# A change to a kernel

A Trainium2 kernel in Tile. Each change is traced through the code before it is run; then its result is given, and at the end why.

## The inputs

From the reference program:

~~~python
D_MODEL = 1024
BATCH = 1
SEQ = 1024
DEPTH = 1
M_HEADS = 4
M_QK = 128
M_V = 256
M_CHUNK = 128
A_HEADS = 8
A_DH = 64
A_DV = 2 * A_DH
Q_BLOCK = 128
ROPE_THETA = 10000.0
D_FF = 2816
CONV_W = 3
EPS = 1e-6
M_QK_W = M_HEADS * M_QK
M_V_W = M_HEADS * M_V
N_GATE = 4 * M_HEADS
A_QK_W = A_HEADS * 2 * A_DH
A_V_W = A_HEADS * A_DV
SPLITS = (M_QK_W, M_QK_W, M_V_W, M_V_W, N_GATE, A_QK_W, A_QK_W, A_V_W, D_MODEL, D_MODEL)
D_IN = sum(SPLITS)
kernel_name = "hybrid_mlstm_diffattn_convffn_encoder"
_first_inputs = setup_inputs
_narrow_inputs = setup_inputs
~~~

The reference program's inputs, by name, type and shape:

~~~text
x: float32 [1, 1024, 1024]
norm1: float32 [1, 1024]
w_in: float32 [1, 1024, 8208]
gate_bias: float32 [1, 16]
m_out_norm: float32 [1, 1024]
q_norm: float32 [1, 64]
k_norm: float32 [1, 64]
lam_q1: float32 [1, 64]
lam_k1: float32 [1, 64]
lam_q2: float32 [1, 64]
lam_k2: float32 [1, 64]
a_out_norm: float32 [1, 128]
p_a: float32 [1, 1024, 1024]
p_b: float32 [1, 1024, 1024]
w_o: float32 [1, 1024, 1024]
norm2: float32 [1, 1024]
w_up: float32 [1, 1024, 5632]
conv_w: float32 [1, 3, 1, 5632]
conv_b: float32 [1, 5632]
w_down: float32 [1, 2816, 1024]
~~~

## The kernel

This version passes the check below. Parts that the changes do not touch are left out, as marked.

~~~python
from contextlib import ExitStack
import numpy as np
import concourse.bass as bass
import concourse.tile as tile
from concourse import mybir
from concourse.masks import make_identity
from concourse._compat import with_exitstack
F32 = mybir.dt.float32
F32R = mybir.dt.float32r
AF = mybir.ActivationFunctionType
ALU = mybir.AluOpType
AX = mybir.AxisListType
PSUM = bass.MemoryType.PSUM
DRAM = bass.MemoryType.DRAM
P = 128
S = 1024
D = 1024
KT = D // P
NB = S // P
MH, MQK, MV = 4, 128, 256
AH, DH, DV = 8, 64, 128
# ... lines 22 to 25 left out
O_MQ, O_MK, O_MV, O_MO, O_MG = 0, 512, 1024, 2048, 3072
O_AQ, O_AK, O_AV, O_GA, O_GB = 3088, 4112, 5136, 6160, 7184
NEG = -1.0e30
def bc(ap, shape):
    return ap.broadcast_to(shape)
class Kern:
    def __init__(self, nc, tc, ctx, I):
        self.nc, self.tc, self.I = nc, tc, I
        self.wp = ctx.enter_context(tc.tile_pool(name="wp", bufs=1))
        self.cp = ctx.enter_context(tc.tile_pool(name="cp", bufs=1))
        self.ps_b = ctx.enter_context(tc.tile_pool(name="ps_b", bufs=2, space=PSUM))
        self.ps_s = ctx.enter_context(tc.tile_pool(name="ps_s", bufs=4, space=PSUM))
        self.dr = ctx.enter_context(tc.tile_pool(name="dr", bufs=1, space=DRAM))
        self.n = 0
    def nm(self, s):
        self.n += 1
        return f"{s}_{self.n}"
    def big(self, dt=F32):
        return self.ps_b.tile([P, 1024], dt, tag="big", name=self.nm("big"))
    def small(self, dt=F32):
        return self.ps_s.tile([P, 512], dt, tag="sm", name=self.nm("sm"))
    def split(self, hi, lo, src, lo_eng=None):
        self.nc.scalar.copy(hi, src)
        (lo_eng or self.nc.vector).tensor_tensor(lo, src, hi.bitcast(F32), op=ALU.subtract)
    def wgran(self, loads, lo_eng=None):
        nc = self.nc
        raw = self.wp.tile([P, 1024], F32, tag="wraw", bufs=2, name=self.nm("wraw"))
        for view, src in loads:
            nc.sync.dma_start(view(raw), src)
        hi = self.wp.tile([P, 1024], F32R, tag="whi", bufs=3, name=self.nm("whi"))
        lo = self.wp.tile([P, 1024], F32R, tag="wlo", bufs=3, name=self.nm("wlo"))
        self.split(hi, lo, raw, lo_eng)
        return hi, lo
    def load_w(self, srcs, lo_eng=None):
        gr = []
        for g in range(2):
            loads, off = [], 0
            for s in srcs:
                n = s.shape[-1]
                loads.append((
                    lambda r, o=off, n=n: r.rearrange("p (k c) -> p k c", k=4)[:, :, o:o + n],
                    s[g * 512:(g + 1) * 512].rearrange("(k p) c -> p k c", p=P)))
                off += n
            hi, lo = self.wgran(loads, lo_eng)
            gr.append((hi.rearrange("p (k c) -> p k c", k=4), lo.rearrange("p (k c) -> p k c", k=4)))
        return lambda k: (gr[k // 4][0][:, k % 4], gr[k // 4][1][:, k % 4])
    def mm3(self, ps, a, b, start, stop):
        mm = self.nc.tensor.matmul
        mm(ps, a[0], b[0], start=start, stop=False)
        mm(ps, a[0], b[1], start=False, stop=False)
        mm(ps, a[1], b[0], start=False, stop=stop)
    def proj_cm(self, ps, w, c0, x, half):
        t = slice(half * 512, half * 512 + 512)
        for k in range(KT):
            wh, wl = w(k)
            self.mm3(ps, (wh[:, c0:c0 + P], wl[:, c0:c0 + P]),
                     (x[0][k][:, t], x[1][k][:, t]), k == 0, k == KT - 1)
    def proj_tm(self, ps, w, x, blk):
        t = slice(blk * P, blk * P + P)
        for k in range(KT):
            self.mm3(ps, (x[0][k][:, t], x[1][k][:, t]), w(k), k == 0, k == KT - 1)
def rstd_pow(K, out, ss, n, scr, width):
    K.nc.vector.tensor_scalar(scr, ss, 1.0 / n, EPS, op0=ALU.mult, op1=ALU.add)
    K.nc.gpsimd.tensor_tensor(out, scr, K.mhalf[:scr.shape[0], :width], op=ALU.pow)
def norm_transpose(K, xb, xT, gain, tmp, g4):
    nc = K.nc
    for half in range(2):
        xs = []
        for b4 in range(4):
            blk = half * 4 + b4
            x = xb(blk)
            ss = tmp.tile([P, 2], F32, tag="nss", bufs=4, name=K.nm("nss"))
            o = g4("nxs")
            nc.scalar.activation(o, x, AF.Square, accum_out=ss[:, 0:1])
            r = tmp.tile([P, 1], F32, tag="nr", bufs=4, name=K.nm("nr"))
            rstd_pow(K, r, ss[:, 0:1], D, ss[:, 1:2], 1)
            nc.vector.tensor_scalar(o, x, r, None, op0=ALU.mult)
            xs.append(o)
        for k in range(KT):
            ps = K.small()
            for b4 in range(4):
                nc.tensor.transpose(ps[:, b4 * P:(b4 + 1) * P], xs[b4][:, k * P:(k + 1) * P], K.ident)
            t = slice(half * 512, half * 512 + 512)
# ... lines 109 to 115 stand in the diff
    R = 36
    with tc.tile_pool(name="ml", bufs=1) as mp:
        def row(tag="rA", bufs=None):
            return mp.tile([R, 1024], F32, tag="r4", bufs=9, name=K.nm("row"))
        def c8(name):
            return mp.tile([R, 8], F32, tag=name, name=name)
        mom = K.cp.tile([P, 8], F32, tag="mom", name="mom")
        nc.sync.dma_start(mom, I["m_out_norm"][0].rearrange("(k p) -> p k", p=P))
        V.tensor_scalar(mom, mom, 0.5, None, op0=ALU.mult)
        graw = mp.tile([P, 8, 16], F32, tag="graw", name="graw")
        nc.sync.dma_start(graw, w_in[:, O_MG:O_MG + 16].rearrange("(k p) c -> p k c", p=P))
        gwh = K.wp.tile([P, 8, P], F32R, tag="whi", bufs=3, name="gwh")
        gwl = K.wp.tile([P, 8, P], F32R, tag="wlo", bufs=3, name="gwl")
        G.memset(gwh.bitcast(F32), 0.0)
        G.memset(gwl.bitcast(F32), 0.0)
        rb = mp.tile([R, 2], F32, tag="rb", name="rb")
        V.memset(rb, 0.0)
        for j, (src, dst) in enumerate(((0, 0), (8, 32), (4, 64), (12, 96))):
            A.copy(gwh[:, :, dst:dst + 4], graw[:, :, src:src + 4])
            V.tensor_tensor(gwl[:, :, dst:dst + 4], graw[:, :, src:src + 4],
                            gwh[:, :, dst:dst + 4].bitcast(F32), op=ALU.subtract)
            p0 = dst % 64
            nc.sync.dma_start(rb[p0:p0 + 4, j // 2:j // 2 + 1],
                              gate_bias[src:src + 4].rearrange("(p o) -> p o", o=1))
        gi, gf = row(), row()
        for half in range(2):
            ps = K.small()
            K.proj_cm(ps, lambda k: (gwh[:, k], gwl[:, k]), 0, xn, half)
            t = slice(half * 512, half * 512 + 512)
            A.activation(gi[:, t], ps[0:R], AF.Identity, bias=rb[:, 0:1])
            A.activation(gf[:, t], ps[64:64 + R], AF.Identity, bias=rb[:, 1:2])
        def ch(r):
            return r.rearrange("p (c l) -> p c l", l=P)
        FW, BW = slice(0, 4), slice(32, 36)
        rst, rneg = row(), row()
        G.memset(rst, 1.0)
        G.memset(rneg, 0.0)
        for rows, pos in ((FW, 0), (BW, P - 1)):
            G.memset(ch(rst)[rows, :, pos:pos + 1], 0.0)
            G.memset(ch(rneg)[rows, :, pos:pos + 1], NEG)
        e = row()
        A.activation(e, gf, AF.Abs)
        A.activation(e, e, AF.Exp, scale=-1.0)
        A.activation(e, e, AF.Ln, bias=1.0)
        V.scalar_tensor_tensor(gf, gf, 0.0, e, op0=ALU.min, op1=ALU.subtract)
        b, M = row(), row()
        G.memset(b, 0.0)
        G.memset(M, 0.0)
        g, me, mn, mpv, ml = c8("g8"), c8("me8"), c8("mn8"), c8("mp8"), c8("ml8")
        for t_ in (g, me, mn, mpv):
            G.memset(t_, 0.0)
        def scan(dst, a_, b_, rows, n, rev, op0, op1, init):
            s = slice(n - 1, None, -1) if rev else slice(0, n)
            V.tensor_tensor_scan(dst[rows, s], a_[rows, s], b_[rows, s], init, op0=op0, op1=op1)
        for rows, rev in ((FW, False), (BW, True)):
            scan(b, rst, gf, rows, 1024, rev, ALU.mult, ALU.add, 0.0)
        V.tensor_tensor(gi, gi, b, op=ALU.subtract)
        c = gi
        for rows, rev in ((FW, False), (BW, True)):
            scan(M, rneg, c, rows, 1024, rev, ALU.add, ALU.max, NEG)
# ... lines 176 to 178 left out
        V.tensor_tensor(ml, g, me, op=ALU.add)
        for rows, rev in ((FW, False), (BW, True)):
            scan(mn, g, ml, rows, 8, rev, ALU.add, ALU.max, 0.0)
# ... lines 182 to 184 left out
        V.tensor_tensor(gm, g, mn, op=ALU.subtract)
        V.tensor_tensor(a1, gm, mpv, op=ALU.add)
# ... lines 187 to 190 left out
        V.tensor_tensor(ch(nu), ch(M), b8(mpv), op=ALU.max)
# ... lines 192 to 198 left out
        V.tensor_tensor(ch(iw), b8(mpv), ch(nu), op=ALU.subtract)
        A.activation(iw, iw, AF.Exp)
        G.dma_start(iw_d, iw)
        V.tensor_tensor(e2, b, nu, op=ALU.add)
        A.activation(e2, e2, AF.Exp, scale=-1.0)
        V.tensor_tensor(ch(e1), ch(c), b8(gm), op=ALU.add)
        A.activation(e1, e1, AF.Exp)
        cols = []
        for nme, r_ in (("cT", c), ("e1T", e1), ("e2T", e2)):
# ... lines 208 to 210 left out
            t_ = mp.tile([P, 8, R], F32, tag=nme, name=nme)
# ... lines 212 to 215 left out
        for d in range(2):
            src = a1_d[32 * d:32 * d + 4, :].rearrange("r c -> (r c)").rearrange("(o n) -> o n", o=1)
            G.dma_start(a1b[:, d, :], bc(src, [P, 32]))
        def project(h):
# ... lines 220 to 228 left out
            for half in range(2):
                ps = K.small()
                for j in range(4):
                    c_ = half * 4 + j
                    T.transpose(ps[:, j * P:(j + 1) * P], kT[:, c_ * P:(c_ + 1) * P], K.ident)
                A.copy(kt[:, half * 4:half * 4 + 4, :].rearrange("p c d -> p (c d)"), ps)
            wv = K.load_w([w_in[:, O_MV + h * MV:O_MV + (h + 1) * MV]])
# ... lines 236 to 252 left out
        def core(h, qT, kT, kt, va):
            st = K.big()
            for j in range(8):
                t = slice(j * P, (j + 1) * P)
                T.matmul(st[:, t], kT[:, t], qT[:, t], start=True, stop=True)
            dirs = []
            for d in range(2):
                rr = 32 * d + h
                pm = mp.tile([P, 1024], F32, tag="r4", bufs=9, name=K.nm("pm"))
                G.dma_start(pm, bc(u_d[rr:rr + 1, :], [P, 1024]))
                for j in range(8):
                    t = slice(j * P, (j + 1) * P)
                    A.activation(pm[:, t], pm[:, t], AF.Exp, bias=cT[:, j, rr:rr + 1])
                sg = 1 if d == 0 else -1
                G.affine_select(ch(pm), ch(pm), pattern=[[0, 8], [sg, P]], compare_op=ALU.is_ge,
                                fill=0.0, base=0, channel_multiplier=-sg)
                V.tensor_tensor(pm, st, pm, op=ALU.mult)
                qs = mp.tile([P, 1024], F32, tag="r4", bufs=9, name=K.nm("qs"))
                G.dma_start(qs, bc(iw_d[rr:rr + 1, :], [P, 1024]))
                G.tensor_tensor(qs, qT, qs, op=ALU.mult)
                kw = mp.tile([P, 8, P], F32, tag="r4", bufs=9, name=K.nm("kw"))
                V.tensor_tensor(kw, kt, bc(e1T[:, :, rr:rr + 1], [P, 8, P]), op=ALU.mult)
                dirs.append([pm, qs, kw, None])
            hs = mp.tile([P, 8, MV], F32, tag="hs", bufs=1, name=K.nm("hs"))
            for i in range(8):
                for d in range(2):
                    rr = 32 * d + h
                    pm, qs, kw, C = dirs[d]
                    j = i if d == 0 else 7 - i
                    t = slice(j * P, (j + 1) * P)
                    nps = K.small()
                    T.matmul(nps[:, :MV + 1], pm[:, t], va[:, j, :], start=True, stop=i == 0)
                    if i > 0:
                        T.matmul(nps[:, :MV + 1], qs[:, t], C, start=False, stop=True)
                    if i < 7:
                        kv = K.small()
                        T.matmul(kv[:, :MV + 1], kw[:, j, :], va[:, j, :], start=True, stop=True)
                        Cn = mp.tile([P, MV + 1], F32, tag="C", bufs=4, name=K.nm("C"))
                        if i == 0:
                            V.tensor_copy(Cn, kv[:, :MV + 1])
                        else:
                            V.scalar_tensor_tensor(Cn, C, a1b[:, d, h * 8 + j:h * 8 + j + 1], kv[:, :MV + 1],
                                                   op0=ALU.mult, op1=ALU.add)
                        dirs[d][3] = Cn
                    dn = mp.tile([P, 2], F32, tag="dn", bufs=4, name=K.nm("dn"))
                    V.tensor_scalar(dn[:, 0:1], nps[:, MV:MV + 1], -1.0, e2T[:, j, rr:rr + 1], op0=ALU.mult, op1=ALU.max)
                    V.tensor_tensor(dn[:, 0:1], dn[:, 0:1], nps[:, MV:MV + 1], op=ALU.max)
                    V.reciprocal(dn[:, 1:2], dn[:, 0:1])
                    if i < 4:
                        A.activation(hs[:, j, :], nps[:, :MV], AF.Copy, scale=dn[:, 1:2])
                    else:
                        V.scalar_tensor_tensor(hs[:, j, :], nps[:, :MV], dn[:, 1:2], hs[:, j, :],
                                               op0=ALU.mult, op1=ALU.add)
            ss = mp.tile([P, 16], F32, tag="mss", bufs=2, name=K.nm("mss"))
            junk = mp.tile([P, MV], F32, tag="mjunk", bufs=1, name=K.nm("mjunk"))
            for j in range(8):
                A.activation(junk, hs[:, j, :], AF.Square, accum_out=ss[:, j:j + 1])
            r8 = mp.tile([P, 8], F32, tag="mr8", bufs=2, name=K.nm("mr8"))
            rstd_pow(K, r8, ss[:, 0:8], MV, ss[:, 8:16], 8)
            for j in range(8):
                V.tensor_scalar(hs[:, j, :], hs[:, j, :], r8[:, j:j + 1], None, op0=ALU.mult)
            return hs
        def finish(h, hs, t1):
            for cb in range(2):
                for half in range(2):
                    t = slice(half * 512, half * 512 + 512)
                    ps = K.small()
                    for j in range(4):
                        T.transpose(ps[:, j * P:(j + 1) * P], hs[:, half * 4 + j, cb * P:(cb + 1) * P], K.ident)
                    V.tensor_scalar(t1[:, cb, t], t1[:, cb, t], 1.0, mom[:, 2 * h + cb:2 * h + cb + 1],
# ... lines 323 to 340 stand in the diff
            t1 = ogate(h)
# ... lines 342 to 350 stand in the diff
    with tc.tile_pool(name="at", bufs=1) as ap:
# ... lines 352 to 358 stand in the diff
        for j in range(2):
            V.tensor_tensor(lq[:, 2 * j, :], lq[:, 2 * j, :], lq[:, 2 * j + 1, :], op=ALU.mult)
            V.tensor_reduce(lam[:, j:j + 1], lq[:, 2 * j, :], op=ALU.add, axis=AX.X)
# ... lines 362 to 521 stand in the diff
    with tc.tile_pool(name="mf", bufs=1) as fp:
        def g4(name, dt=F32):
            return fp.tile([P, 1024], dt, tag="g4", bufs=43, name=K.nm(name))
        def h2(name):
            return [g4(name + "h", F32R) for _ in range(KT)], [g4(name + "l", F32R) for _ in range(KT)]
        def load_h(src, name):
            h = h2(name)
            for k in range(KT):
                raw = g4("hraw")
                nc.sync.dma_start(raw, src[k * P:(k + 1) * P, :])
                K.split(h[0][k], h[1][k], raw)
            return h
        ya = [None] * KT
        y = None
        for gidx, (src, pname) in enumerate(((ha_d, "p_a"), (hb_d, "p_b"))):
            hx = load_h(src, pname)
            if gidx == 1:
                y = h2("y")
            for cg in range(4):
                w = K.load_w([I[pname][0][:, cg * 256:cg * 256 + 256]])
                for cb in range(2):
                    m = cg * 2 + cb
                    tg = g4("tgl")
                    nc.sync.dma_start(tg, sig_d[gidx][m * P:(m + 1) * P, :])
                    if gidx == 0:
                        ya[m] = g4("ya")
                    for half in range(2):
                        t = slice(half * 512, half * 512 + 512)
                        ps = K.small()
                        K.proj_cm(ps, w, cb * P, hx, half)
                        if gidx == 0:
                            V.scalar_tensor_tensor(ya[m][:, t], tg[:, t], 1.0, ps, op0=ALU.add, op1=ALU.mult)
                        else:
                            V.scalar_tensor_tensor(tg[:, t], tg[:, t], 1.0, ps, op0=ALU.add, op1=ALU.mult)
                            V.tensor_tensor(tg[:, t], tg[:, t], ya[m][:, t], op=ALU.add)
                            K.split(y[0][m][:, t], y[1][m][:, t], tg[:, t])
        xv = I["x"][0]
        acc = []
        for blk in range(NB):
            a_ = g4("x1")
            nc.sync.dma_start(a_, xv[blk * P:(blk + 1) * P, :])
            acc.append(a_)
        for half in range(2):
            for cg in range(4):
                w = K.load_w([I["w_o"][0][:, cg * 256:cg * 256 + 256]])
                for bp in range(2):
                    ps = K.small()
                    for j in range(2):
                        K.proj_tm(ps[:, j * 256:(j + 1) * 256], w, y, half * 4 + bp * 2 + j)
                    for j in range(2):
                        a_ = acc[half * 4 + bp * 2 + j][:, cg * 256:cg * 256 + 256]
                        V.scalar_tensor_tensor(a_, ps[:, j * 256:(j + 1) * 256], 0.5, a_, op0=ALU.mult, op1=ALU.add)
        g2 = fp.tile([P, KT], F32, tag="g2", name="g2")
        nc.sync.dma_start(g2, I["norm2"][0].rearrange("(k p) -> p k", p=P))
        xn = h2("xn2")
        norm_transpose(K, lambda blk: acc[blk], xn, g2, fp, g4)
        ffn(K, fp, g4, acc, xn, out)
def ffn(K, fp, g4, acc, xn, out):
    nc, tc, I = K.nc, K.tc, K.I
    V, G, A, T = nc.vector, nc.gpsimd, nc.scalar, nc.tensor
    w_up, w_dn = I["w_up"][0], I["w_down"][0]
    cw = fp.tile([P, 3, 44], F32, tag="cw", name="cw")
    cb = fp.tile([P, 44], F32, tag="cb", name="cb")
    for t in range(3):
        nc.sync.dma_start(cw[:, t, :], I["conv_w"][0][t, 0].rearrange("(k p) -> p k", p=P))
    nc.sync.dma_start(cb, I["conv_b"][0].rearrange("(k p) -> p k", p=P))
    def conv(j, w, c0):
        u = K.big()
        for half in range(2):
            K.proj_cm(u[:, half * 512:half * 512 + 512], w, c0, xn, half)
        c = g4("cv")
        A.activation(c, u, AF.Identity, bias=cb[:, j:j + 1], scale=cw[:, 1, j:j + 1])
        V.scalar_tensor_tensor(c[:, 1:], u[:, :1023], cw[:, 0, j:j + 1], c[:, 1:], op0=ALU.mult, op1=ALU.add)
        V.scalar_tensor_tensor(c[:, :1023], u[:, 1:], cw[:, 2, j:j + 1], c[:, :1023], op0=ALU.mult, op1=ALU.add)
        return c
    def up(j):
        w = K.load_w([w_up[:, j * P:(j + 1) * P], w_up[:, DFF + j * P:DFF + (j + 1) * P]])
        g = conv(NFF + j, w, P)
        A.activation(g, g, AF.Gelu_apprx_tanh)
        a = conv(j, w, 0)
        V.tensor_tensor(a, a, g, op=ALU.mult)
        hh = g4("fhh", F32R)
        hl = g4("fhl", F32R)
        K.split(hh, hl, a)
        return hh, hl
    def down(j0, hs):
        ws = [K.wgran([(lambda r: r, w_dn[(j0 + i) * P:(j0 + i + 1) * P, :])]) for i in range(2)]
        last = j0 + 2 == NFF
        for blk in range(NB):
            t = slice(blk * P, (blk + 1) * P)
            for half in range(2):
                o = slice(half * 512, half * 512 + 512)
                ps = K.small()
                for i in range(2):
                    K.mm3(ps, (hs[i][0][:, t], hs[i][1][:, t]), (ws[i][0][:, o], ws[i][1][:, o]), i == 0, i == 1)
                V.tensor_tensor(acc[blk][:, o], acc[blk][:, o], ps, op=ALU.add)
            if last:
                nc.sync.dma_start(out[blk * P:(blk + 1) * P, :], acc[blk])
    prev = None
    for j in range(0, NFF, 2):
        hs = [up(j), up(j + 1)]
        if prev is not None:
            down(*prev)
        prev = (j, hs)
    down(*prev)
@with_exitstack
def encoder_block(ctx, tc, I, out):
    nc = tc.nc
    K = Kern(nc, tc, ctx, I)
    K.ident = K.cp.tile([P, P], F32, tag="ident", name="ident")
    make_identity(nc, K.ident)
    K.identr = K.cp.tile([P, P], F32R, tag="identr", name="identr")
    nc.scalar.copy(K.identr, K.ident)
    K.ones = K.cp.tile([P, P], F32, tag="ones", name="ones")
    nc.vector.memset(K.ones, 1.0)
    K.mhalf = K.cp.tile([P, 8], F32, tag="mhalf", name="mhalf")
    nc.vector.memset(K.mhalf, -0.5)
    g1 = K.cp.tile([P, KT], F32, tag="g1", name="g1")
    nc.sync.dma_start(g1, I["norm1"][0].rearrange("(k p) -> p k", p=P))
    ha_d = K.dr.tile([D, S], F32, tag="ha_d", name="ha_d")
    hb_d = K.dr.tile([D, S], F32, tag="hb_d", name="hb_d")
    sig_d = [K.dr.tile([D, S], F32, tag=f"sig{i}", name=f"sig{i}") for i in range(2)]
    xv = I["x"][0]
    stop = I.get("_stop")
    with tc.tile_pool(name="xp", bufs=1) as xp:
        xn = [[xp.tile([P, 1024], F32R, tag=f"xn{i}_{k}", name=f"xn{i}_{k}") for k in range(KT)] for i in range(2)]
        with tc.tile_pool(name="p0", bufs=1) as p0:
            def load_x(blk):
                t = p0.tile([P, 1024], F32, tag="x", bufs=4, name=K.nm("x"))
# ... lines 651 to 661 stand in the diff
    merge_ffn(K, ha_d, hb_d, sig_d, out)
_INS = ["x", "norm1", "w_in", "gate_bias", "m_out_norm", "q_norm", "k_norm", "lam_q1", "lam_k1", "lam_q2",
        "lam_k2", "a_out_norm", "p_a", "p_b", "w_o", "norm2", "w_up", "conv_w", "conv_b", "w_down"]
def rope_const():
# ... lines 666 to 672 stand in the diff
    nc = _bacc.Bacc("TRN2", target_bir_lowering=False, num_devices=1)
    arrays, I = {}, {}
    data = {n: np.ascontiguousarray(inputs[n]) for n in _INS}
    data["rope_cos"], data["rope_sin"] = rope_const()
    for name, a in data.items():
        arrays[f"in_{name}_dram"] = a
        I[name] = nc.dram_tensor(f"in_{name}_dram", a.shape, mybir.dt.from_np(a.dtype), kind="ExternalInput").ap()
    out = nc.dram_tensor("out_dram", (1, S, D), F32, kind="ExternalOutput").ap()
    with tile.TileContext(nc) as tc:
        encoder_block(tc, I, out[0])
    r = _run(nc, [arrays], core_ids=[0])
    return r.results[0]["out_dram"]
~~~

## The check

Each version is built for the chip and then run in the instruction-level simulator with its race detector on. The run must end, and the outputs must be finite and agree with the reference within bounds. A version can fail by a data race, a semaphore race, a deadlock, NaN or inf, wrong values, a read of memory that it has not written, or a refusal by the build. The simulator fills memory that was never written with NaN and refuses most reads of bytes that still belong to an earlier tile. Tile gives a tile its slot at its first write; tiles of one tag take their slots in the order in which the code first writes them, while other ready work may be reordered; a deadlock over slots is found when the kernel is built. The race detector takes semaphore waits and drains, with what follows from them, as order. Queue order serves between TensorE's matmuls and transposes, except in the row-tile case below; on another engine it does not order a compute instruction's write after an earlier compute instruction's read, whatever the distance. It also counts as data races, when nothing orders them, two engines on one PSUM bank and 32-partition quadrant, reads included; two matmuls from different row tiles of one tiling mode into one bank and quadrant; and two Pool instructions in which different Q7 cores both read or both write the same 16 partitions, the cores being counted from each operand's start partition. A wait on an engine's compute instruction covers its earlier compute instructions. Most reads of SBUF or PSUM bytes last written under another tensor's name are refused, padding included.

## Change 1, to the kernel above

~~~diff
--- before.py
+++ after.py
@@ -109,7 +109,7 @@
             nc.scalar.activation(xT[0][k][:, t], ps, AF.Copy, scale=gain[:, k:k + 1])
             nc.vector.scalar_tensor_tensor(xT[1][k][:, t], ps, gain[:, k:k + 1],
                                            xT[0][k][:, t].bitcast(F32), op0=ALU.mult, op1=ALU.subtract)
-def mlstm(K, xn, gate_bias, ha_d, sig_d):
+def mlstm(K, xn, gate_bias, ha_d):
     nc, tc, I = K.nc, K.tc, K.I
     w_in = I["w_in"][0]
     V, G, A, T = nc.vector, nc.gpsimd, nc.scalar, nc.tensor
@@ -323,18 +323,6 @@
                                     op0=ALU.add, op1=ALU.mult)
                     V.tensor_tensor(t1[:, cb, t], t1[:, cb, t], ps, op=ALU.mult)
                 nc.sync.dma_start(ha_d[(2 * h + cb) * P:(2 * h + cb + 1) * P, :], t1[:, cb, :])
-        def gates(gidx):
-            off = (O_GA, O_GB)[gidx]
-            for cg in range(4):
-                w = K.load_w([w_in[:, off + cg * 256:off + cg * 256 + 256]])
-                for cb in range(2):
-                    tg = mp.tile([P, 1024], F32, tag="tg", bufs=2, name=K.nm("tg"))
-                    for half in range(2):
-                        ps = K.small()
-                        K.proj_cm(ps, w, cb * P, xn, half)
-                        A.activation(tg[:, half * 512:half * 512 + 512], ps, AF.Tanh, scale=0.5)
-                    m = cg * 2 + cb
-                    nc.sync.dma_start(sig_d[gidx][m * P:(m + 1) * P, :], tg)
         cur = project(0)
         for h in range(MH):
             hs = core(h, *cur)
@@ -342,9 +330,7 @@
             if h + 1 < MH:
                 cur = project(h + 1)
             finish(h, hs, t1)
-        for gidx in range(2):
-            gates(gidx)
-def attention(K, xn, hb_d):
+def attention(K, xn, hb_d, sig_d):
     nc, tc, I = K.nc, K.tc, K.I
     w_in = I["w_in"][0]
     V, G, A, T = nc.vector, nc.gpsimd, nc.scalar, nc.tensor
@@ -352,7 +338,7 @@
         aon = ap.tile([P, 1], F32, tag="aon", name="aon")
         nc.sync.dma_start(aon, I["a_out_norm"][0].rearrange("(p o) -> p o", o=1))
         V.tensor_scalar(aon, aon, 1.0 - LAM_INIT, None, op0=ALU.mult)
-        lq = ap.tile([P, 4, DH], F32, tag="lq", name="lq")
+        lq = ap.tile([P, 4, DH], F32, tag="gq", name="lq")
         for j, nme in enumerate(("lam_q1", "lam_k1", "lam_q2", "lam_k2")):
             nc.sync.dma_start(lq[:, j, :], bc(I[nme], [P, DH]))
         lam = ap.tile([P, 4], F32, tag="lam", name="lam")
@@ -362,160 +348,233 @@
         A.activation(lam[:, 0:2], lam[:, 0:2], AF.Exp)
         V.tensor_tensor(lam[:, 2:3], lam[:, 1:2], lam[:, 0:1], op=ALU.subtract)
         V.tensor_scalar(lam[:, 2:3], lam[:, 2:3], -LAM_INIT, None, op0=ALU.add)
-        TA = ap.tile([P, 8, 2, DH], F32, tag="TA", name="TA")
-        TB = ap.tile([P, 8, 2, DH], F32, tag="TB", name="TB")
-        cs = ap.tile([P, 2, 8, 32], F32, tag="st", name="cs")
-        gq = lq
-        nc.sync.dma_start(cs[:, 0], I["rope_cos"].rearrange("(b p) f -> p b f", p=P))
-        nc.sync.dma_start(cs[:, 1], I["rope_sin"].rearrange("(b p) f -> p b f", p=P))
-        gq = ap.tile([P, 2, DH], F32, tag="gq", name="gq")
-        nc.sync.dma_start(gq[:, 0, :], bc(I["q_norm"], [P, DH]))
-        nc.sync.dma_start(gq[:, 1, :], bc(I["k_norm"], [P, DH]))
-        V.tensor_scalar(gq[:, 0, :], gq[:, 0, :], DH ** -0.5, None, op0=ALU.mult)
-        gn = ap.tile([P, 2, DH], F32, tag="gn", name="gn")
-        V.tensor_scalar(gn, gq, -1.0, None, op0=ALU.mult)
-        for j in range(2):
-            def gb(src, hf):
-                return bc(src[:, j, hf * 32:hf * 32 + 32].rearrange("p (o f) -> p o f", o=1), [P, 8, 32])
-            V.tensor_tensor(TA[:, :, j, 0:32], cs[:, 0], gb(gq, 0), op=ALU.mult)
-            V.tensor_tensor(TA[:, :, j, 32:64], cs[:, 0], gb(gq, 1), op=ALU.mult)
-            V.tensor_tensor(TB[:, :, j, 0:32], cs[:, 1], gb(gn, 1), op=ALU.mult)
-            V.tensor_tensor(TB[:, :, j, 32:64], cs[:, 1], gb(gq, 0), op=ALU.mult)
-        def project_v(hp):
-            wv = K.load_w([w_in[:, O_AV + hp * 256:O_AV + hp * 256 + 256]])
-            vs = [(ap.tile([P, 8, DV], F32R, tag="vh", bufs=3, name=K.nm("vh")),
-                   ap.tile([P, 8, DV], F32R, tag="vl", bufs=3, name=K.nm("vl"))) for _ in range(2)]
-            for bp in range(4):
-                ps = K.small()
-                for j in range(2):
-                    K.proj_tm(ps[:, j * 256:(j + 1) * 256], wv, xn, bp * 2 + j)
-                p3 = ps.rearrange("p (j v) -> p j v", j=2)
-                for hh in range(2):
-                    o = slice(bp * 2, bp * 2 + 2)
-                    K.split(vs[hh][0][:, o, :], vs[hh][1][:, o, :], p3[:, :, hh * DV:(hh + 1) * DV])
-            return vs
-        def project_qk(h):
-            w = K.load_w([w_in[:, O_AQ + h * 128:O_AQ + h * 128 + 128], w_in[:, O_AK + h * 128:O_AK + h * 128 + 128]])
-            qs, ks = [], []
-            for bp in range(4):
-                ps = K.small()
-                for j in range(2):
-                    K.proj_tm(ps[:, j * 256:(j + 1) * 256], w, xn, bp * 2 + j)
-                raw = ap.tile([P, 512], F32, tag="raw", bufs=2, name=K.nm("raw"))
-                A.copy(raw, ps)
-                sq = ap.tile([P, 512], F32, tag="sq", bufs=1, name=K.nm("sq"))
-                A.activation(sq, raw, AF.Square)
-                ss = ap.tile([P, 24], F32, tag="qss", bufs=2, name=K.nm("qss"))
-                V.tensor_reduce(ss[:, 0:8], sq.rearrange("p (c d) -> p c d", d=DH), op=ALU.add, axis=AX.X)
-                rstd_pow(K, ss[:, 16:24], ss[:, 0:8], DH, ss[:, 8:16], 8)
-                r3 = raw.rearrange("p (c d) -> p c d", d=DH)
-                V.tensor_tensor(r3, r3, bc(ss[:, 16:24].rearrange("p (c o) -> p c o", o=1), [P, 8, DH]), op=ALU.mult)
-                def v5(t_):
-                    return t_.rearrange("p (a c h d) -> p a c h d", a=4, c=2, h=2)
-                ta = TA[:, bp * 2:bp * 2 + 2].rearrange("p b t d -> p (b t) d").rearrange("p a (o d) -> p a o d", o=1)
-                tb = TB[:, bp * 2:bp * 2 + 2].rearrange("p b t d -> p (b t) d").rearrange("p a (h d) -> p a h d", h=2)
-                m1 = ap.tile([P, 512], F32, tag="m1", bufs=1, name=K.nm("m1"))
-                V.tensor_tensor(m1.rearrange("p (a c d) -> p a c d", a=4, c=2),
-                                raw.rearrange("p (a c d) -> p a c d", a=4, c=2),
-                                bc(ta, [P, 4, 2, DH]), op=ALU.mult)
-                m2 = sq
-                for c_ in range(2):
-                    V.tensor_tensor(v5(m2)[:, :, c_], v5(raw)[:, :, c_, ::-1, :], tb, op=ALU.mult)
-                V.tensor_tensor(m1, m1, m2, op=ALU.add)
-                st = ap.tile([P, 2, 5, P], F32R, tag="st", bufs=1, name=K.nm("st"))
-                x5 = m1.rearrange("p (b t c d) -> p b t c d", b=2, t=2, c=2)
-                for c_ in range(2):
-                    hs_ = slice(c_ * DH, c_ * DH + DH)
-                    ls_ = slice((1 - c_) * DH, (1 - c_) * DH + DH)
-                    A.copy(st[:, :, c_, hs_], x5[:, :, 0, c_, :])
-                    V.tensor_tensor(st[:, :, c_, ls_], x5[:, :, 0, c_, :], st[:, :, c_, hs_].bitcast(F32), op=ALU.subtract)
-                    s2 = st[:, :, 2 + c_, :].rearrange("p b (o d) -> p b o d", o=2)
-                    A.copy(s2, bc(x5[:, :, 1, c_:c_ + 1, :], [P, 2, 2, DH]))
-                    V.tensor_tensor(st[:, :, 4, hs_], x5[:, :, 1, c_, :], st[:, :, 2 + c_, 0:DH].bitcast(F32), op=ALU.subtract)
-                q_ = ap.tile([P, 2, 256], F32R, tag="qst", bufs=6, name=K.nm("qst"))
-                if bp % 2 == 0:
-                    k_ = ap.tile([P, 3, 512], F32R, tag="kst", bufs=3, name=K.nm("kst"))
-                    ks.append(k_)
-                ko = slice((bp % 2) * 256, (bp % 2) * 256 + 256)
-                for s0, dst in ((0, q_[:, :, :]), (2, ks[-1][:, 0:2, ko]), (4, ks[-1][:, 2:3, ko])):
-                    n = 2 if s0 < 4 else 1
-                    pt = K.small(F32R)
-                    for s_ in range(n):
-                        for j in range(2):
-                            T.transpose(pt[:, s_ * 256 + j * P:s_ * 256 + (j + 1) * P], st[:, j, s0 + s_, :], K.identr)
-                    src = pt[:, :n * 256].rearrange("p (s t) -> p s t", s=n)
-                    if s0 == 2:
-                        V.tensor_copy(dst, src.bitcast(F32))
-                    else:
-                        A.copy(dst, src)
-                qs.append(q_)
-            return qs, ks
-        def core(h, qs, ks, v):
-            vh, vl = v
-            for qp in range(4):
-                ws = []
-                inv = ap.tile([P, 8], F32, tag="inv", bufs=2, name=K.nm("inv"))
-                for j in range(2):
-                    t = slice(j * P, (j + 1) * P)
-                    sm = ap.tile([P, 8], F32, tag="smx", bufs=3, name=K.nm("smx"))
-                    pt = []
-                    for c_ in range(2):
-                        sp = K.big()
-                        hr = slice(c_ * DH, c_ * DH + DH)
-                        for half in range(2):
-                            o = sp[:, half * 512:half * 512 + 512]
-                            T.matmul(o, qs[qp][:, c_, t], ks[half][:, c_, :], start=True, stop=False)
-                            T.matmul(o, qs[qp][hr, c_, t], ks[half][hr, 2, :], start=False, stop=True)
-                        V.tensor_reduce(sm[:, c_:c_ + 1], sp, op=ALU.max, axis=AX.X)
-                        V.tensor_scalar(sm[:, c_:c_ + 1], sm[:, c_:c_ + 1], -1.0, None, op0=ALU.mult)
-                        p_ = ap.tile([P, 1024], F32, tag=f"p{c_}", bufs=2, name=K.nm("p"))
-                        A.activation(p_, sp, AF.Exp, bias=sm[:, c_:c_ + 1], accum_out=sm[:, 2 + c_:3 + c_])
-                        pt.append(p_)
-                    V.reciprocal(sm[:, 4:6], sm[:, 2:4])
-                    V.tensor_copy(inv[:, j:j + 1], sm[:, 4:5])
-                    V.scalar_tensor_tensor(sm[:, 6:7], sm[:, 5:6], lam[:, 2:3], sm[:, 2:3], op0=ALU.mult, op1=ALU.mult)
-                    V.scalar_tensor_tensor(pt[0], pt[1], sm[:, 6:7], pt[0], op0=ALU.mult, op1=ALU.add)
-                    ws.append(pt[0])
-                po = K.small()
-                for kp in range(4):
-                    pt = K.small()
-                    for kk in range(2):
-                        for j in range(2):
-                            kb = kp * 2 + kk
-                            T.transpose(pt[:, kk * 256 + j * P:kk * 256 + (j + 1) * P], ws[j][:, kb * P:(kb + 1) * P], K.ident)
-                    wh = ap.tile([P, 512], F32R, tag="wTh", bufs=3, name=K.nm("wTh"))
-                    wl = ap.tile([P, 512], F32R, tag="wTl", bufs=3, name=K.nm("wTl"))
-                    K.split(wh, wl, pt)
-                    for kk in range(2):
+        cos = ap.tile([P, 8, 32], F32, tag="cos", name="cos")
+        sin = ap.tile([P, 8, 2, 32], F32, tag="sin", name="sin")
+        nc.sync.dma_start(cos, I["rope_cos"].rearrange("(b p) f -> p b f", p=P))
+        nc.sync.dma_start(sin, I["rope_sin"].rearrange("(b p) (h f) -> p b h f", p=P, h=2))
+        gq = ap.tile([P, 2, 2, DH], F32, tag="gq", name="gq")
+        for c_ in range(2):
+            nc.sync.dma_start(gq[:, 0, c_, :], bc(I["q_norm"], [P, DH]))
+            nc.sync.dma_start(gq[:, 1, c_, :], bc(I["k_norm"], [P, DH]))
+        V.tensor_scalar(gq[:, 0], gq[:, 0], DH ** -0.5, None, op0=ALU.mult)
+        class Obj:
+            pass
+        def load_v(hp):
+            o = Obj()
+            o.w = K.load_w([w_in[:, O_AV + hp * 256:O_AV + hp * 256 + 256]], G)
+            o.v = [(ap.tile([P, 8, DV], F32R, tag="vh", bufs=3, name=K.nm("vh")),
+                    ap.tile([P, 8, DV], F32R, tag="vl", bufs=3, name=K.nm("vl"))) for _ in range(2)]
+            return o
+        def v_piece(o, bp):
+            ps = K.small()
+            for j in range(2):
+                K.proj_tm(ps[:, j * 256:(j + 1) * 256], o.w, xn, bp * 2 + j)
+            p3 = ps.rearrange("p (j v) -> p j v", j=2)
+            for hh in range(2):
+                t = slice(bp * 2, bp * 2 + 2)
+                K.split(o.v[hh][0][:, t, :], o.v[hh][1][:, t, :], p3[:, :, hh * DV:(hh + 1) * DV])
+        def load_qk(h):
+            o = Obj()
+            o.w = K.load_w([w_in[:, O_AQ + h * 128:O_AQ + h * 128 + 128], w_in[:, O_AK + h * 128:O_AK + h * 128 + 128]], G)
+            o.q, o.k = [], []
+            return o
+        def qk_piece(o, bp):
+            ps = K.small()
+            for j in range(2):
+                K.proj_tm(ps[:, j * 256:(j + 1) * 256], o.w, xn, bp * 2 + j)
+            raw = ap.tile([P, 512], F32, tag="raw", bufs=2, name=K.nm("raw"))
+            A.copy(raw, ps)
+            sq = ap.tile([P, 512], F32, tag="sq", bufs=1, name=K.nm("sq"))
+            A.activation(sq, raw, AF.Square)
+            G.tensor_tensor(raw.rearrange("p (b c) -> p b c", b=2), raw.rearrange("p (b c) -> p b c", b=2),
+                            bc(gq.rearrange("p t c d -> p (t c d)").rearrange("p (o c) -> p o c", o=1), [P, 2, 256]),
+                            op=ALU.mult)
+            ss = ap.tile([P, 24], F32, tag="qss", bufs=2, name=K.nm("qss"))
+            V.tensor_reduce(ss[:, 0:8], sq.rearrange("p (c d) -> p c d", d=DH), op=ALU.add, axis=AX.X)
+            rstd_pow(K, ss[:, 16:24], ss[:, 0:8], DH, ss[:, 8:16], 8)
+            r3 = raw.rearrange("p (c d) -> p c d", d=DH)
+            V.tensor_tensor(r3, r3, bc(ss[:, 16:24].rearrange("p (c o) -> p c o", o=1), [P, 8, DH]), op=ALU.mult)
+            m1 = ap.tile([P, 512], F32, tag="m1", bufs=1, name=K.nm("m1"))
+            m2 = sq
+            def v4(t_):
+                return t_.rearrange("p (b g f) -> p b g f", b=2, g=8)
+            def v5(t_):
+                return t_.rearrange("p (b g h f) -> p b g h f", b=2, g=4, h=2)
+            cb_ = cos[:, bp * 2:bp * 2 + 2].rearrange("p b (o f) -> p b o f", o=1)
+            V.tensor_tensor(v4(m1), v4(raw), bc(cb_, [P, 2, 8, 32]), op=ALU.mult)
+            for j in range(2):
+                sb_ = sin[:, bp * 2 + j:bp * 2 + j + 1]
+                G.tensor_tensor(v5(m2)[:, j], v5(raw)[:, j, :, ::-1, :], bc(sb_, [P, 4, 2, 32]), op=ALU.mult)
+            V.tensor_tensor(m1, m1, m2, op=ALU.add)
+            st = ap.tile([P, 2, 5, P], F32R, tag="st", bufs=1, name=K.nm("st"))
+            x5 = m1.rearrange("p (b t c d) -> p b t c d", b=2, t=2, c=2)
+            for c_ in range(2):
+                hs_ = slice(c_ * DH, c_ * DH + DH)
+                ls_ = slice((1 - c_) * DH, (1 - c_) * DH + DH)
+                A.copy(st[:, :, c_, hs_], x5[:, :, 0, c_, :])
+                V.tensor_tensor(st[:, :, c_, ls_], x5[:, :, 0, c_, :], st[:, :, c_, hs_].bitcast(F32), op=ALU.subtract)
+                s2 = st[:, :, 2 + c_, :].rearrange("p b (o d) -> p b o d", o=2)
+                A.copy(s2, bc(x5[:, :, 1, c_:c_ + 1, :], [P, 2, 2, DH]))
+                V.tensor_tensor(st[:, :, 4, hs_], x5[:, :, 1, c_, :], st[:, :, 2 + c_, 0:DH].bitcast(F32), op=ALU.subtract)
+            o.st = st
+        def qk_turn(o, bp):
+            st = o.st
+            q_ = ap.tile([P, 2, 256], F32R, tag="qst", bufs=5, name=K.nm("qst"))
+            if bp % 2 == 0:
+                o.k.append(ap.tile([P, 3, 512], F32R, tag="kst", bufs=3, name=K.nm("kst")))
+            ko = slice((bp % 2) * 256, (bp % 2) * 256 + 256)
+            for s0, dst in ((0, q_[:, :, :]), (2, o.k[-1][:, 0:2, ko]), (4, o.k[-1][:, 2:3, ko])):
+                n = 2 if s0 < 4 else 1
+                pt = K.small(F32R)
+                for s_ in range(n):
+                    for j in range(2):
+                        T.transpose(pt[:, s_ * 256 + j * P:s_ * 256 + (j + 1) * P], st[:, j, s0 + s_, :], K.identr)
+                A.copy(dst, pt[:, :n * 256].rearrange("p (s t) -> p s t", s=n))
+            o.q.append(q_)
+        def soft(o, st, j):
+            t = slice(j * P, (j + 1) * P)
+            sm = ap.tile([P, 8], F32, tag="smx", bufs=3, name=K.nm("smx"))
+            pt = []
+            for c_ in range(2):
+                sp = K.big()
+                hr = slice(c_ * DH, c_ * DH + DH)
+                for half in range(2):
+                    out = sp[:, half * 512:half * 512 + 512]
+                    T.matmul(out, o.q[st.qp][:, c_, t], o.k[half][:, c_, :], start=True, stop=False)
+                    T.matmul(out, o.q[st.qp][hr, c_, t], o.k[half][hr, 2, :], start=False, stop=True)
+                V.tensor_reduce(sm[:, c_:c_ + 1], sp, op=ALU.max, axis=AX.X, negate=True)
+                p_ = ap.tile([P, 1024], F32, tag=f"p{c_}", bufs=3 - 2 * c_, name=K.nm("p"))
+                A.activation(p_, sp, AF.Exp, bias=sm[:, c_:c_ + 1], accum_out=sm[:, 2 + c_:3 + c_])
+                pt.append(p_)
+            V.reciprocal(sm[:, 4:6], sm[:, 2:4])
+            V.tensor_copy(st.inv[:, j:j + 1], sm[:, 4:5])
+            V.scalar_tensor_tensor(sm[:, 6:7], sm[:, 5:6], lam[:, 2:3], sm[:, 2:3], op0=ALU.mult, op1=ALU.mult)
+            V.scalar_tensor_tensor(pt[0], pt[1], sm[:, 6:7], pt[0], op0=ALU.mult, op1=ALU.add)
+            st.w.append(pt[0])
+        def step(h, qp, v):
+            st = Obj()
+            st.h, st.qp, st.v, st.w = h, qp, v, []
+            st.inv = ap.tile([P, 8], F32, tag="inv", bufs=3, name=K.nm("inv"))
+            return st
+        def av(st):
+            vh, vl = st.v
+            po = K.small()
+            wT = []
+            def turn(kp):
+                pt = K.small()
+                for kk in range(2):
+                    for j in range(2):
                         kb = kp * 2 + kk
-                        o = slice(kk * 256, kk * 256 + 256)
-                        K.mm3(po[:, :256], (vh[:, kb, :], vl[:, kb, :]), (wh[:, o], wl[:, o]), kb == 0, kb == 7)
-                og = ap.tile([P, 256], F32, tag="og", bufs=2, name=K.nm("og"))
-                osq = ap.tile([P, 256], F32, tag="osq", bufs=1, name=K.nm("osq"))
-                A.activation(og, po[:, :256], AF.Copy, scale=aon)
-                A.activation(osq, po[:, :256], AF.Square)
-                pr = K.small()
-                for j in range(2):
-                    T.matmul(pr[:, j:j + 1], osq[:, j * P:(j + 1) * P], K.ones[:, 0:1], start=True, stop=True)
-                V.tensor_tensor(inv[:, 2:4], inv[:, 0:2], inv[:, 0:2], op=ALU.mult)
-                V.tensor_tensor(inv[:, 4:6], pr[:, 0:2], inv[:, 2:4], op=ALU.mult)
-                rstd_pow(K, inv[:, 2:4], inv[:, 4:6], DV, inv[:, 6:8], 2)
-                V.tensor_tensor(inv[:, 2:4], inv[:, 2:4], inv[:, 0:2], op=ALU.mult)
-                pb = K.small()
-                for j in range(2):
-                    dg = ap.tile([P, P], F32, tag="dg", bufs=2, name=K.nm("dg"))
-                    V.tensor_scalar(dg, K.ident, inv[:, 2 + j:3 + j], None, op0=ALU.mult)
-                    T.matmul(pb[:, j * P:(j + 1) * P], K.ones, dg, start=True, stop=True)
-                V.tensor_tensor(og, og, pb[:, :256], op=ALU.mult)
-                nc.sync.dma_start(hb_d[h * DV:(h + 1) * DV, qp * 256:qp * 256 + 256], og)
-        vs = project_v(0)
-        cur = project_qk(0)
-        for h in range(AH):
-            core(h, *cur, vs[h % 2])
-            if h % 2 == 1 and h + 1 < AH:
-                vs = project_v((h + 1) // 2)
-            if h + 1 < AH:
-                cur = project_qk(h + 1)
+                        T.transpose(pt[:, kk * 256 + j * P:kk * 256 + (j + 1) * P], st.w[j][:, kb * P:(kb + 1) * P], K.ident)
+                wh = ap.tile([P, 512], F32R, tag="wTh", bufs=2, name=K.nm("wTh"))
+                wl = ap.tile([P, 512], F32R, tag="wTl", bufs=2, name=K.nm("wTl"))
+                K.split(wh, wl, pt)
+                wT.append((wh, wl))
+            turn(0)
+            for kp in range(4):
+                if kp < 3:
+                    turn(kp + 1)
+                wh, wl = wT[kp]
+                for kk in range(2):
+                    kb = kp * 2 + kk
+                    o = slice(kk * 256, kk * 256 + 256)
+                    K.mm3(po[:, :256], (vh[:, kb, :], vl[:, kb, :]), (wh[:, o], wl[:, o]), kb == 0, kb == 7)
+            st.og = ap.tile([P, 256], F32, tag="og", bufs=2, name=K.nm("og"))
+            st.osq = ap.tile([P, 256], F32, tag="osq", bufs=1, name=K.nm("osq"))
+            A.activation(st.og, po[:, :256], AF.Copy, scale=aon)
+            A.activation(st.osq, po[:, :256], AF.Square)
+            st.po = po
+        def tail1(st):
+            po, inv = st.po, st.inv
+            for j in range(2):
+                T.matmul(po[:, 256 + j:257 + j], st.osq[:, j * P:(j + 1) * P], K.ones[:, 0:1], start=True, stop=True)
+            V.tensor_tensor(inv[:, 2:4], inv[:, 0:2], inv[:, 0:2], op=ALU.mult)
+            V.tensor_tensor(inv[:, 4:6], po[:, 256:258], inv[:, 2:4], op=ALU.mult)
+            rstd_pow(K, inv[:, 2:4], inv[:, 4:6], DV, inv[:, 6:8], 2)
+            V.tensor_tensor(inv[:, 2:4], inv[:, 2:4], inv[:, 0:2], op=ALU.mult)
+            st.dg = []
+            for j in range(2):
+                dg = ap.tile([P, P], F32, tag="dg", bufs=2, name=K.nm("dg"))
+                V.tensor_scalar(dg, K.ident, inv[:, 2 + j:3 + j], None, op0=ALU.mult)
+                st.dg.append(dg)
+        def tail2(st):
+            po = st.po
+            for j in range(2):
+                T.matmul(po[:, j * P:(j + 1) * P], K.ones, st.dg[j], start=True, stop=True)
+            V.tensor_tensor(st.og, st.og, po[:, :256], op=ALU.mult)
+            nc.sync.dma_start(hb_d[st.h * DV:(st.h + 1) * DV, st.qp * 256:st.qp * 256 + 256], st.og)
+        gst = {}
+        def gate_piece(n):
+            m, half = (n // 2) % 8, n % 2
+            gidx = n // 16
+            if n % 4 == 0:
+                off = (O_GA, O_GB)[gidx] + m * P
+                gst["w"] = K.load_w([w_in[:, off:off + 256]], G)
+            ps = K.small()
+            K.proj_cm(ps, gst["w"], (m % 2) * P, xn, half)
+            tg = ap.tile([P, 512], F32, tag="tg", bufs=2, name=K.nm("tg"))
+            A.activation(tg, ps, AF.Tanh, scale=0.5)
+            nc.sync.dma_start(sig_d[gidx][m * P:(m + 1) * P, half * 512:half * 512 + 512], tg)
+        print("free", tile.free_sbuf_bytes_per_partition(tc))
+        vo = load_v(0)
+        o = load_qk(0)
+        for bp in range(4):
+            qk_piece(o, bp)
+            v_piece(vo, bp)
+            qk_turn(o, bp)
+        cur = step(0, 0, vo.v[0])
+        soft(o, cur, 0)
+        soft(o, cur, 1)
+        on = vn = None
+        ng = 0
+        def filler(h, n):
+            nonlocal on, vn, ng
+            if n == 0 and h % 2 == 1 and h + 1 < AH:
+                vn = load_v((h + 1) // 2)
+            if n == 4 and h + 1 < AH:
+                on = load_qk(h + 1)
+            if n < 4 and h % 2 == 1 and h + 1 < AH:
+                v_piece(vn, n)
+            elif n < 4:
+                for _ in range(2 if h == AH - 1 else 1):
+                    gate_piece(ng)
+                    ng += 1
+            elif h + 1 < AH:
+                qk_piece(on, n - 4)
+            else:
+                for _ in range(2):
+                    gate_piece(ng)
+                    ng += 1
+        for i in range(AH * 4):
+            h, qp = i // 4, i % 4
+            nxt = None
+            if i + 1 < AH * 4:
+                h2_, q2_ = (i + 1) // 4, (i + 1) % 4
+                vv = vn if (h2_ % 2 == 0 and q2_ == 0) else vo
+                nxt = step(h2_, q2_, vv.v[h2_ % 2])
+            edge = qp == 3 or nxt is None
+            if not edge:
+                soft(o, nxt, 0)
+            filler(h, 2 * qp)
+            av(cur)
+            if not edge:
+                soft(o, nxt, 1)
+            if qp >= 2 and h + 1 < AH:
+                qk_turn(on, 2 * qp - 4)
+            filler(h, 2 * qp + 1)
+            tail1(cur)
+            if qp >= 2 and h + 1 < AH:
+                qk_turn(on, 2 * qp - 3)
+            if edge and nxt is not None:
+                soft(on, nxt, 0)
+                soft(on, nxt, 1)
+            tail2(cur)
+            if qp == 3:
+                o = on
+                if h % 2 == 1:
+                    vo = vn
+            cur = nxt
+        assert ng == 32
 def merge_ffn(K, ha_d, hb_d, sig_d, out):
     nc, tc, I = K.nc, K.tc, K.I
     V, G, A, T = nc.vector, nc.gpsimd, nc.scalar, nc.tensor
@@ -651,11 +710,11 @@
                 nc.sync.dma_start(t, xv[blk * P:(blk + 1) * P, :])
                 return t
             norm_transpose(K, load_x, xn, g1, p0, lambda n: p0.tile([P, 1024], F32, tag="nxs", bufs=4, name=K.nm(n)))
-        mlstm(K, xn, I["gate_bias"][0], ha_d, sig_d)
+        mlstm(K, xn, I["gate_bias"][0], ha_d)
         if stop == "mlstm":
             nc.sync.dma_start(out, ha_d)
             return
-        attention(K, xn, hb_d)
+        attention(K, xn, hb_d, sig_d)
         if stop == "attn":
             nc.sync.dma_start(out, hb_d)
             return
@@ -666,7 +725,8 @@
     pos = np.arange(S, dtype=np.float32)
     inv = np.float32(10000.0) ** (-np.arange(0, DH, 2, dtype=np.float32) / np.float32(DH))
     ang = pos[:, None] * inv[None, :].astype(np.float32)
-    return np.cos(ang).astype(np.float32), np.sin(ang).astype(np.float32)
+    cos, sin = np.cos(ang).astype(np.float32), np.sin(ang).astype(np.float32)
+    return cos, np.ascontiguousarray(np.concatenate([-sin, sin], axis=1))
 def kernel(**inputs):
     import concourse.bacc as _bacc
     from concourse.bass_utils import run_bass_kernel_spmd as _run
~~~

### Trace

1. Hunks in order.
- `mlstm` loses `sig_d`, `gates` and its two calls; tag `tg` leaves pool `ml`.
- `attention` gains `sig_d`; `lq` moves to tag `gq` (one slot).
- The tables `TA`, `TB`, `cs`, `gn` become `cos` [P,8,32], `sin` [P,8,2,32] and `gq` [P,2,2,64].
- `project_v` becomes `load_v`/`v_piece`. `project_qk` becomes `load_qk`/`qk_piece`/`qk_turn`. `core` becomes `soft`/`av`/`tail1`/`tail2`. Bufs: `qst` 5, `kst` 3, `p0` 3, `p1` 1, `wTh`/`wTl` 2, `inv` 3.
- `pr` and `pb` vanish; `po` serves for both.
- `gate_piece` writes `sig_d` through `tg` [P,512].
- A driver loop interleaves the parts; a `print` of free bytes is added.
- `rope_const` returns sin as `[-sin, sin]`, 64 wide.

2. Removed gates. `merge_ffn` reads all eight row blocks of both `sig_d`. Does the new code write them all? Even heads 0, 2, 4, 6 call one piece for n = 0..3: 16 pieces. Head 7 calls two for each n = 0..7: 16 more. `n // 16` selects the tensor, `(n // 2) % 8` the rows, `n % 2` the half. The total is 32, matching `assert ng == 32`. At n=2, `m % 2` is 1, the second 128 columns of the load made at n=0. Coverage is complete.

3. `lq` shares one slot with `gq`. Both are 1024 bytes. The last reads of `lq` are the products and reductions into `lam`, before the first DMA into `gq` in the code, and no later line reads `lq`. The slot passes over cleanly.

4. Rope values. `raw` holds per block q c0, q c1, k c0, k c1. The Pool multiply uses `gq` flattened as (t c d), the same order. `sq` is taken from `raw` above that multiply, so the norm uses the ungained values, and Tile tracks the write after the read. `m1` is x·cos. `m2` is `::-1` over the half index times `[-sin, sin]`: first half −x2·sin, second half x1·sin. Broadcasts are [P,2,1,32] to [P,2,8,32] and [P,1,2,32] to [P,4,2,32], which match their views. Pool operands are all SBUF, legal for GpSimd. Values agree with the old tables.

5. `po` reuse. `og` and `osq` read columns 0..255 before `tail1` writes 256 and 257 with `start=True`. That clears bits of the bank, not data, as the Trainium skill's PSUM page states, and no accumulation is open there. `tail2` overwrites columns 0..255 after that. Tile serializes engines sharing the bank within one tensor. The values stand.

6. `p0` with 3 slots: `cur` holds two, `soft(o, nxt, 0)` takes the third, and `soft(o, nxt, 1)` comes after `av(cur)`, the last reader of `cur.w`. At an edge both come after `av`. `p1` is consumed inside `soft`. `osq` is read in `tail1` before the next `av`. No wait on a later instruction here.

7. `qst` and `kst`. `qk_turn(on, 0)` comes at qp=2 after both `soft` calls for qp=3, so the old head's tiles have had their last reads. The `st` slot alternates piece, turn, piece, turn. `vh`: at h=1, `vn` needs two slots; one is spare and `v[0]` was last read by head 0. These close.

8. SBUF total at attention, in bytes.
- `xp`: 65536. `wp`: 8192 + 12288 + 12288 = 32768. `cp`: 1536 + 96 = 1632.
- `ap`: `aon`, `gq`, `lam`, `cos`, `sin` 4160; `vh`, `vl` 24576; `raw` 4096; `sq` 2048; `qss` 192; `m1` 2048; `st` 5120; `qst` 10240; `kst` 18432; `smx` 96; `p0` 12288; `p1` 4096; `inv` 96; `wTh`, `wTl` 8192; `og` 2048; `osq` 1024; `dg` 1024; `tg` 4096. Sum 103872.
- Total 203808, against about 212992 usable. It fits by about 9 KiB.

9. Weight slots. `load_w` runs `for g in range(2)`, each calling `wgran`, which allocates one `whi` and one `wlo` with `bufs=3`. Each load therefore holds two of three slots until its last matmul. Do any two loads overlap? In the driver loop the gate weights end at n=3 and `load_qk` comes at n=4. `load_v` at n=0 is finished by `v_piece(vn, 3)`. In head 7 the gate groups follow one another. The loop is fine.

10. The prologue differs: `vo = load_v(0)` then `o = load_qk(0)`, both before any piece.
- `vo.w` granule 0: slot 0. `vo.w` granule 1: slot 1.
- `o.w` granule 0: slot 2. `o.w` granule 1: a fourth tile, no slot.
It must wait for the release of a `vo.w` granule. Granule 0 is last read in `v_piece(vo, 3)`, for k=3 of its second block; granule 1 even later.

11. Can `v_piece(vo, 3)` run first through reordering? Follow the first writes of tag `sm`. `qk_piece(o, 0)` takes the first `ps`; its matmuls for k=0..3 use `o.w` granule 0 and may run. At k=4, `gr[k // 4]` is granule 1, not loaded, so `A.copy(raw, ps)` cannot run. `v_piece(vo, 0)` may take its `ps` and finish, since `vo.w` is present. Next in code order come the three `pt` tiles of `qk_turn(o, 0)`, also tag `sm`. Their first write is a transpose of `st`, which derives from `m1`, from `raw`, from the stalled `ps`. `v_piece(vo, 1)` has its `ps` behind those `pt` tiles, and tiles of one tag are first written in code order. So pieces 1, 2 and 3 cannot start.

12. The cycle: `o.w` granule 1 first write → release of `vo.w` granule 0 → `v_piece(vo, 3)` → `sm` slot order behind `qk_turn(o, 0)` → `st` → `raw` → `qk_piece(o, 0)` at k=4 → `o.w` granule 1. A free PSUM bank does not break it, because order and not count blocks it. The old code used `project_v(0)` completely before `project_qk(0)` loaded, so three slots sufficed.

13. Other items. `negate=True` on `tensor_reduce` and `tile.free_sbuf_bytes_per_partition` are builder features whose definitions are not printed; nothing is concluded from them. The `sin` DMA has contiguous (h f), so it is an ordinary load.

14. Weighing: values, PSUM reuse and SBUF space hold. The cycle over `whi`/`wlo` in the prologue is certain on every schedule that keeps the tag order, and is met while building, before any data moves. The forecast is a deadlock found when the slots are assigned.

Verdict before the run: it deadlocks (chance of passing: 4 in 100).

### Result

The version deadlocked.

~~~text
DeadlockException: Deadlock detected!
Tile whi_527_3494 (needed by I-3496, InstTensorCopy from kernel.py::48) is waiting for a slot of tag 'whi' of pool 'wp' (bufs=3); all of that tag's slots are held by whi_514_3470, whi_517_3476, whi_524_3487.
Tile wraw_595_4143 (needed by I-4144, InstDMACopy from kernel.py::54) is waiting for a slot of tag 'wraw' of pool 'wp' (bufs=2); all of that tag's slots are held by wraw_526_3491, wraw_592_4137.
If the tiles on a line above must be live at the same time, raise bufs= for their tag or give some of them another tag.
  line 741, in kernel: with tile.TileContext(nc) as tc:
~~~

## Trying a fix

Steps 10 to 12 found this. `whi_514_3470` and `whi_517_3476` are the `vo.w` granules, `whi_524_3487` is `o.w` granule 0, and `whi_527_3494` is the fourth tile. The `wraw_595_4143` wait is a later load queued behind. One cure is to let the value pieces precede `load_qk(0)`.

~~~diff
--- before.py
+++ after.py
@@ -518,8 +518,9 @@
         print("free", tile.free_sbuf_bytes_per_partition(tc))
         vo = load_v(0)
+        for bp in range(4):
+            v_piece(vo, bp)
         o = load_qk(0)
         for bp in range(4):
             qk_piece(o, bp)
-            v_piece(vo, bp)
             qk_turn(o, bp)
         cur = step(0, 0, vo.v[0])
~~~

All readers of `vo.w` now precede the first write of `o.w` and need no tile of the query-key path, so both granules can be released and three `whi` slots suffice. No buffer count or space total changes. The driver loop already finishes one load's pieces before the next load. The remaining risk is a fault that the build error hid, such as a race in the shared `po` bank; the tracked accesses make that unlikely. Chance of passing: 84 in 100.

The patched version passed the check.

The run bears out the cause: with all four value pieces ahead of `load_qk(0)` the build finds an order, and no second fault shows in the check; the patched version was not run on a chip. The patch cures the fault. It gives up the prologue's interleaving of `v_piece` with `qk_piece`, while the driver loop's interleaving stays. No other printed load repeats the slip.

## Why change 1 failed

The check's text supplies the deciding rule: tiles of one tag are first written in the order in which the code writes them. A free `sm` bank therefore could not let `v_piece(vo, 1)` pass the `pt` tiles of `qk_turn(o, 0)`.

On a chip. The build stops while the instructions are being ordered, so no program exists and nothing reaches a chip.

The trace in hindsight. Steps 10 to 12 decided it, and the runs bear them out. The patched version keeps `negate=True` and the `print` of free bytes, so both doubts left in step 13 are settled for this check.

To carry over. When weight loads are hoisted ahead of interleaved pieces, multiply loads by granules per load against `bufs`, in the prologue as well as in the loop. If the total exceeds it, check whether the last readers of enough held granules can run without the waiting tiles, counting the first-write order of every tag on the way. The same count holds for SBUF or PSUM tiles that share one tag of one pool.
